# A change to a kernel

A Trainium2 kernel in raw Bass. Each change is traced through the code before it is run; then its result is given, and at the end why.

## The inputs

From the reference program:

~~~python
D_MODEL = 1024
BATCH = 1
SEQ = 512
DEPTH = 1
HEAD_DIM_A = 64
WIDTH_A = D_MODEL // 2
N_HEADS_A = WIDTH_A // HEAD_DIM_A
HEAD_DIM_B = 64
WIDTH_B = D_MODEL // 2
N_HEADS_B = WIDTH_B // HEAD_DIM_B
CONV_K = 5
CHUNK = 64
N_DIR = 2
N_GROUPS = 4
EXPERTS_PER_GROUP = 8
N_EXPERTS = N_GROUPS * EXPERTS_PER_GROUP
TOP_K = 2
D_EXPERT = D_MODEL // 4
N_MOD = 6
EPS = 1e-6
NEG_INF = -1e30
SPLIT_WIDTHS = (3 * WIDTH_A, WIDTH_A, 2 * N_DIR * N_HEADS_A,
                2 * WIDTH_B, WIDTH_B, WIDTH_B, 2 * N_DIR * N_HEADS_B, 2 * D_MODEL)
D_IN = sum(SPLIT_WIDTHS)
SPLIT_POINTS = tuple(sum(SPLIT_WIDTHS[: i + 1]) for i in range(len(SPLIT_WIDTHS) - 1))
DEPTH_2 = 2
MLA_HEADS = 4
QK_NOPE_DIM = 128
QK_ROPE_DIM = 64
QK_HEAD_DIM = QK_NOPE_DIM + QK_ROPE_DIM
V_HEAD_DIM = 128
Q_LORA_RANK = 256
KV_LORA_RANK = 128
ROPE_THETA = 10000.0
SB_HEADS = 4
SB_HEAD_DIM = 128
D_FF = 2816
CONV_WIDTH = 3
BLOCK_Q = 128
SUB = 16
N_SUB = BLOCK_Q // SUB
MLA_WIDTH = MLA_HEADS * V_HEAD_DIM
def setup_inputs(seed=0):
    out = dict(first_inputs(seed))
    for name, value in second_inputs(seed + 1).items():
        if name != "x":
            out[name + "_2"] = value
    return out
def setup_inputs(seed=0):
    import zlib
    import numpy as np
    out = dict(_drawn_inputs(seed))
    spreads = {}
    factors = {'ada_b': 5.421,
     'norm_mix_g': 8.0,
     'norm_ffn_g': 5.012,
     'gdn_norm_g': 8.0,
     'mlstm_i_bias': 31.403,
     'mlstm_f_bias': 2.734,
     'mlstm_norm_g': 8.0,
     'final_norm_g': 2.78,
     'g_norm1_2': 8.0,
     'b_in_2': 7.641,
     'g_q_lat_2': 8.0,
     'g_kv_lat_2': 8.0,
     'g_q_head_2': 8.0,
     'g_k_head_2': 8.0,
     'g_norm2_2': 6.512,
     'b_conv_2': 7.055}
    for name, (base, spread) in spreads.items():
        noise = np.random.default_rng([zlib.crc32(name.encode()), seed]).standard_normal(out[name].shape)
        drawn = base * np.exp(spread * noise) if base else spread * noise
        out[name] = __import__('jax').numpy.asarray(drawn.astype(out[name].dtype))
    for name, factor in factors.items():
        out[name] = (out[name] * factor).astype(out[name].dtype)
    return out
~~~

## The kernel

This version passes the check below. Parts that the changes do not touch are left out, as marked.

~~~python
from contextlib import ExitStack
import concourse.bass as bass
from concourse import mybir
ALU = mybir.AluOpType
ACT = mybir.ActivationFunctionType
F32 = mybir.dt.float32
I32 = mybir.dt.int32
U32 = mybir.dt.uint32
AX_X = mybir.AxisListType.X
P = 128
S = 512
NT = S // P
D = 1024
KC = D // P
EPS = 1e-6
NEG = -1e30
WA = 512
NH = 8
HD = 64
CH = 64
NMOD = 6 * KC
TAPS = 5
NE = 32
DE = 256
NG = 4
RING = 3
SLOT = KC * 512
LAYERS = 2
DFF = 2816
FT = DFF // P
MH = 4
NOPE, ROPE = 128, 64
# ... lines 33 to 35 left out
MASKS = ["ident", "ones", "cum0", "cum1", "blk64", "cinc", "coff",
         "ncaus", "nml0", "nml1", "trin", "negones", "sbneg", "sbpast", "rot", "iota"]
# ... lines 38 to 54 stand in the diff
    p, f = np.arange(P)[:, None], np.arange(P)[None, :]
    same = p // CH == f // CH
    hide = lambda keep: np.where(keep, 0.0, NEG)
    rot = np.zeros((P, P))
    for half in (0, ROPE):
        for m in range(half, half + ROPE // 2):
# ... lines 61 to 63 left out
    made = {
# ... lines 65 to 69 left out
def freq_array():
    import numpy as np
    half = ROPE // 2
    inv = (1.0 / (10000.0 ** (np.arange(half, dtype=np.float32) * np.float32(2.0 / ROPE)))).astype(np.float32)
    return np.concatenate([inv, inv, inv, inv])[:, None]
class Own:
    def __init__(self, eng, sem):
        self.eng, self.sem, self.n, self.reg, self.per = eng, sem, 0, None, 0
    def __call__(self, ins):
        self.n += 1
        ins.then_inc(self.sem, 1)
        self.eng.wait_ge(self.sem, self.n if self.reg is None else self.reg * self.per + self.n)
# ... lines 82 to 87 left out
def build(nc, a, hn_rows, idx_rows, y_rows, out):
    with ExitStack() as ctx:
        def sb(name, shape, dt=F32):
            return ctx.enter_context(nc.sbuf_tensor(name, shape, dt))
        def sem(name):
# ... lines 93 to 99 stand in the diff
        PACK = sb("PACK", [P, 3, P])
        VEC = sb("VEC", [P, 3, P])
        MOD = sb("MOD", [P, NMOD])
        GAIN = sb("GAIN", [P, 2, KC])
        CACT = sb("CACT", [P, 2, KC])
        MODL = sb("MODL", [P, LAYERS, NMOD])
        EPSC = sb("EPSC", [P, 4])
        GW = sb("GW", [P, KC, 64])
# ... lines 108 to 110 left out
        SQ = sb("SQ", [P, 2, S])
        RSTD = sb("RSTD", [P, S])
        TMP = sb("TMP", [P, 2, S])
        HBT = sb("HBT", [P, NT, S])
        COS, SIN = HBT[:, 0, :], HBT[:, 1, :]
        ROW = HBT[:, 2, :]
        CPAD = sb("CPAD", [P, 2 * (S + 4)])
# ... lines 118 to 122 left out
        PSALL = ctx.enter_context(nc.psum_tensor("PSALL", [P, 8, 512], F32))
        PS = [PSALL[:, i, :] for i in range(8)]
        def ar(off, *shape):
            n = 1
            for s in shape:
                n *= s
            assert off + n <= ARENA_N, (off, shape)
            v = AR[:, off:off + n]
            if len(shape) == 2:
                v = v.rearrange("p (a b) -> p a b", b=shape[1])
            elif len(shape) == 3:
                v = v.rearrange("p (a b c) -> p a b c", b=shape[1], c=shape[2])
            elif len(shape) == 4:
                v = v.rearrange("p (a b c d) -> p a b c d", b=shape[1], c=shape[2], d=shape[3])
            return v
        V_GMIX, V_GFFN, V_GFIN, V_ADAB, V_C, V_BCONV = 0, 8, 16, 24, 72, 80
        V2_ADAB, V2_G1, V2_G2, V2_GQL, V2_GKV, V2_C, V2_BIN, V2_GQH, V2_GKH = 0, 48, 56, 64, 66, 67, 75, 106, 108
        w_loaded = [sem(f"w_loaded{r}") for r in range(RING)]
        consts_in, pack_in, x_in = sem("consts_in"), sem("pack_in"), sem("x_in")
        pack_zero, pack1_in = sem("pack_zero"), sem("pack1_in")
        cols_done, cols_ready = sem("cols_done"), sem("cols_ready")
        filled = sem("filled")
        xt_done, h_ready = sem("xt_done"), sem("h_ready")
# ... lines 146 to 148 left out
        sq_ready, ss_done, rstd_ready, hn_ready = sem("sq_ready"), sem("ss_done"), sem("rstd_ready"), sem("hn_ready")
        proj_done, proj_taken = sem("proj_done"), sem("proj_taken")
# ... lines 151 to 158 stand in the diff
            sem("gd_raw"), sem("gd_spread"), sem("gd_dist"), sem("gd_decay"), sem("gd_lower"))
        gd_inv, gd_kg, gd_pass, gd_pass_out, gd_solved = (
# ... lines 161 to 173 left out
        ml_exps, ml_gate_t, ml_h, ml_masked, ml_out = sem("ml_exps"), sem("ml_gate_t"), sem("ml_h"), sem("ml_masked"), sem("ml_out")
        ml_prod, ml_scan, ml_st = sem("ml_prod"), sem("ml_scan"), sem("ml_st")
# ... lines 176 to 186 stand in the diff
        wt_done, wt_ready = sem("wt_done"), sem("wt_ready")
        hnt_done, hnt_copied, routed, ranked = (
# ... lines 189 to 193 left out
        gathered, y_written, u_loaded, d_loaded, u_chosen, d_chosen = (
            [sem(f"{n}{j}") for j in range(2)] for n in ("gathered", "y_written", "u_loaded", "d_loaded", "u_chosen", "d_chosen"))
        y_gathered = [sem(f"y_gathered{t}") for t in range(NT)]
        block = ctx.enter_context(nc.Block())
        def load(sp, n, it, parts, after):
            if after is not None:
                sp.wait_ge(*after)
            for dst, src in parts:
                sp.dma_start(dst, src).then_inc(w_loaded[n % RING], 32 // len(parts))
        def arrived(eng, n, it):
            v = n // RING * 32 + 32
            eng.wait_ge(w_loaded[n % RING], v if it is None else it[0] * (it[1] // RING * 32) + v)
        B1 = ADA_FIRST - 12
        def slot(n, kt=KC, cols=512):
            return W[n % RING][:, 0:kt * cols].rearrange("p (k n) -> p k n", n=cols)
# ... lines 209 to 214 left out
        def setup_loads_act(act):
            act.dma_start(MK[:, :, :].rearrange("p m f -> p (m f)"), a["masks"]).then_inc(pack1_in, 16)
            act.wait_ge(pack_zero, 1)
            for name, pk, r0, nr in PACK1:
                v = a[name]
                flat = {1: "(r c) -> r c", 2: "o (r c) -> (o r) c", 3: "o t (r c) -> (o t r) c"}[len(v.shape)]
                act.dma_start(PACK[r0:r0 + nr, pk, :], v.rearrange(flat, c=P)).then_inc(pack1_in, 16)
# ... lines 222 to 266 left out
        def ada_block_dve(dve, own, b, w, c):
# ... lines 268 to 271 left out
            for k in range(1, KC):
                ins = dve.scalar_tensor_tensor(acc, w[:, k, :], c[:, k:k + 1], acc, ALU.mult, ALU.add)
                own(ins) if k < KC - 1 else ins.then_inc(ada_acc, 1)
        def ada_block_pe(pe, b):
            pe.wait_ge(ada_acc, b + 1)
            bank, c0 = (5, 4 * b) if b < N_ADA else (7, 4 * (b - N_ADA))
# ... lines 278 to 288 left out
        def gain_dve(dve, own, j, g):
            c0 = (3 * j + 1) * KC
# ... lines 291 to 364 left out
        def group(pe, g, it, products, tiles_ready=None):
            for _ in group_steps(pe, g, it, products, tiles_ready):
                pass
# ... lines 368 to 373 left out
        def take(act, g, it):
            act.wait_ge(proj_done, (g if it is None else it[0] * it[1] + g) + 1)
            return PS[g % 4]
        def channel_products(w, m, rhs, kt=KC, width=P):
            return [(w[:, k, m * P:m * P + width], rhs[:, k, :]) for k in range(kt)]
        def token_products(w, t, lhs, kt=KC):
# ... lines 380 to 382 left out
        def merge_pe(pe, n0, g0, it, gi, left, right, beside=None):
# ... lines 384 to 408 left out
        def merge_dve(dve, own, q, g0, it, beside=None):
# ... lines 410 to 417 left out
        def residual_act(act, q, g0, it, gate, norm=None):
            for c in range(KC):
                if c >= 2:
                    act.wait_ge(res_added, q * KC + c - 1)
                b = take(act, g0 + c, it)
                act.activation(TMP[:, c % 2, :], b[:, :], ACT.Copy, scale=MOD[:, gate + c:gate + c + 1]
                               ).then_inc(proj_taken, 1)
                if norm is not None and c >= 2:
                    square_act(act, norm, c - 2)
            if norm is not None:
                for c in (KC - 2, KC - 1):
                    act.wait_ge(res_added, q * KC + c + 1)
                    square_act(act, norm, c)
        def residual_dve(dve, own, q, g0, it, beside=None):
            for c in range(KC):
                if beside:
                    beside(dve, own, c, True)
                v = g0 + c + 1
                dve.wait_ge(proj_taken, v if it is None else it[0] * it[1] + v)
                dve.tensor_tensor(H[:, c, :], H[:, c, :], TMP[:, c % 2, :], ALU.add).then_inc(res_added, 1)
        def out_pe(pe, q, n0, g0, it, gi, beside=None, norm=None):
# ... lines 439 to 457 left out
            def silu(m):
                act.wait_ge(conv_done, idx0 + m + 1)
                act.activation(dst[:, m, :], TMP[:, (idx0 + m) % 2, :], ACT.Silu).then_inc(conv_out, 1)
# ... lines 461 to 487 left out
        MD = SQ
        MLC = SM[:, 0:128].rearrange("p (d w t h) -> p d w t h", d=2, w=2, t=NT)
# ... lines 490 to 720 left out
        RAW, XINV, TMPB = ar(16384, 2, 32, 32), ar(18432, 2, 32, 32), ar(20480, 512)
# ... lines 722 to 725 left out
        KT, AT = (W[(B1 + n) % RING][:, :].rearrange("p (d b i) -> p d b i", d=2, i=HD) for n in (17, 18))
# ... lines 727 to 735 left out
        CD = CPAD[:, 576:640].rearrange("p (c d h) -> p c d h", c=8, d=2)
# ... lines 737 to 831 left out
        QUAD = [slice(32 * q, 32 * q + 32) for q in range(4)]
# ... lines 833 to 1215 left out
        def router_dve(dve, own):
# ... lines 1217 to 1288 left out
            made, chosen = PS[5][:, 0:MOE_SLOTS], PS[3][:, 0:OVERFLOW]
# ... lines 1290 to 1331 left out
                sp.dma_start(down_tile(s, x), expert_rows("w_down", 2 * ORDER[s] + x)).then_inc(d_loaded[s % 2], 16)
# ... lines 1333 to 1382 left out
                        pool.indirect_dma_start(down_tile(s + 1, x), None, any_expert_rows("w_down"), chosen_expert(s + 1, x),
                                                bounds_check=NE * P - 1, oob_is_err=False).then_inc(d_chosen[(s + 1) % 2], 16)
# ... lines 1385 to 1387 left out
        def moe_pe(pe):
# ... lines 1389 to 1396 left out
            def up(s):
# ... lines 1398 to 1415 left out
            def down(s):
# ... lines 1417 to 1494 left out
        def rope_tables_pool(pool):
            pool.wait_ge(merged, KC)
            pool.wait_ge(proj_done, 68)
            pool.dma_start(COS.bitcast(I32), a["positions_2"].to_broadcast([P, S])).then_inc(pos_in, 16)
        def rope_tables_dve(dve, own):
            dve.wait_ge(pos_in, 16)
            dve.wait_ge(consts_in, N_CONST)
            ang, k = TMP[:, 0, :], TMP[:, 1, :]
            dve.wait_ge(res_added, KC)
# ... lines 1504 to 1514 left out
            dve.sem_inc(rope_arg, 1)
# ... lines 1516 to 1519 left out
        QLAT, KVLAT, KROPE = ar(18944, 2, S), ar(19968, S), ar(20480, S)
# ... lines 1521 to 1523 left out
        QR, KR = ar(12288, MH // 2, S), ar(14336, MH, S)
# ... lines 1525 to 1528 left out
        GATE = [TMP[:, 0, :], TMP[:, 1, :], SQ[:, 0, :], SQ[:, 1, :], RSTD[:, :], GW[:, :, :].rearrange("p k n -> p (k n)"),
                HBT[:, 2, :], HBT[:, 3, :], CPAD[:, 0:S], CPAD[:, S:2 * S],
                KSB[:, 0, :], KSB[:, 1, :], KSB[:, 2, :], KSB[:, 3, :], VSB[:, 0, :], VSB[:, 1, :]]
        def past(tiles, j, c0=None, c1=S):
            at = (0, 512, 896, 1152)[j] - j * P
# ... lines 1534 to 1544 stand in the diff
        vec = lambda name, i=0: VEC[:, 0, V2[name] + i:V2[name] + i + 1]
        conv_col = lambda k, m: VEC[:, 1 + k // 2, 44 * (k % 2) + m:44 * (k % 2) + m + 1]
        conv_bias = lambda m: VEC[:, 2, 44 + m:44 + m + 1]
        lay = lambda L, w: w[bass.ds(L, 1)]
        def layer_pack_pool(pool, L):
            pool.wait_ge(cols_done, L * 3 + 3)
            def vrows(name, r0, c0, n):
                src = lay(L, a[name + "_2"])[:, c0:c0 + n * P].rearrange("o (r c) -> (o r) c", c=P)
                pool.dma_start(PACK[r0:r0 + n, 0, :], src).then_inc(pack_in, 16)
            def half(name, r0, c0):
                for at in (0, ROPE):
                    pool.dma_start(PACK[r0:r0 + 1, 0, at:at + ROPE], lay(L, a[name + "_2"])[:, c0:c0 + ROPE]).then_inc(pack_in, 16)
# ... lines 1557 to 1564 left out
            for name, r0 in (("g_q_head", V2["gq"]), ("g_k_head", V2["gk"])):
                vrows(name, r0, 0, 1)
                half(name, r0 + 1, NOPE)
            for k in range(3):
                src = lay(L, a["w_conv_2"])[:, k, :].rearrange("o (r c) -> (o r) c", c=P)
# ... lines 1570 to 1586 stand in the diff
            arrived(pe, LB + 12, (L, L_BLOCKS))
            w = slot(LB + 12, cols=448)
            for m in range(4):
                if m < 3:
                    group(pe, LG + GL["lat"] + m, (L, L_GROUPS), channel_products(w, m, HN),
                          (hn_ready, L * 16 + 3 * KC) if m == 0 else None)
# ... lines 1593 to 1595 left out
        def lat_proj_act(act, L):
            gi = (L, L_GROUPS)
            act.wait_ge(vec_ready, L + 1)
            dst = [QLAT[:, 0, :], QLAT[:, 1, :], KVLAT, KROPE]
            for m in range(4):
                act.activation(dst[m], take(act, LG + m, gi)[:, :], ACT.Identity, bias=vec("b_lat", m)).then_inc(proj_taken, 1)
        def sb_proj_steps(pe, L):
            it, gi = (L, L_BLOCKS), (L, L_GROUPS)
# ... lines 1604 to 1613 left out
        def sb_proj_act(act, L, i):
            b = take(act, LG + sbg(i), (L, L_GROUPS))
            m = i % 4
            if i < 4:
                act.activation(QSB[:, m, :], b[:, :], ACT.Identity, scale=SB_SCALE, bias=SMB[:, m:m + 1]).then_inc(proj_taken, 1)
            elif i < 8:
                act.activation(KSB[:, m, :], b[:, :], ACT.Identity, bias=vec("b_ksb", m)).then_inc(proj_taken, 1)
            else:
                act.activation(VSB[:, m, :], b[:, :], ACT.Copy).then_inc(proj_taken, 1)
# ... lines 1623 to 1626 left out
        def gate_steps(pe, L):
            it, gi = (L, L_BLOCKS), (L, L_GROUPS)
# ... lines 1629 to 1632 left out
                yield from group_steps(pe, LG + GL["gate"] + i, gi, channel_products(slot(n), m, HN), bank=6 + i % 2, ahead=1)
# ... lines 1634 to 1639 left out
        def sb_pe(pe, L, beside):
# ... lines 1641 to 1649 left out
            def sums(h):
                sp = SPB[h % 2]
                for j in SUM_ORDER:
                    pe.wait_ge(sb_sp, L * 16 + (4 * h + NT - j))
                    add = lambda l, r, o, last: pe.matmul(tri(h % 2, j)[:, o - j * P:o - j * P + r.shape[-1]], l, r, start=False, stop=last,
                                                          skip_group_check=True)
# ... lines 1656 to 1685 left out
        def sb_act(act, own, L):
# ... lines 1687 to 1695 left out
            def weights(h):
                for j in SUM_ORDER:
                    act.wait_ge(sb_r, L * 16 + (4 * h + SUMMED[j]))
                    act.activation(past(ATT[h % 2], j), tri(h % 2, j), ACT.Exp).then_inc(sb_a, 1)
            def result(h):
                act.wait_ge(sb_y, L * 4 + (h + 1))
                act.activation(YS[:, h, :], PS[3 * (h % 2)][:, :], ACT.Copy).then_inc(sb_out, 1)
# ... lines 1703 to 1714 left out
        def sb_dve(dve, own, L):
            def absolute(h):
                for j in reversed(range(NT)):
# ... lines 1718 to 1720 left out
                    dve.scalar_tensor_tensor(past(ATT[h % 2], j), positive, 2.0, z, ALU.mult, ALU.subtract
                                             ).then_inc(sb_abs, 1)
            def softplus(h):
                for j in reversed(range(NT)):
# ... lines 1725 to 1727 left out
                    sd = past(SPB[h % 2], j, c1=(j + 1) * P)
                    dve.tensor_tensor(sd, sd, mask["sbpast"], ALU.mult).then_inc(sb_sp, 1)
            for pair in (0, 2):
# ... lines 1731 to 1737 stand in the diff
                for h in (pair, pair + 1):
                    softplus(h)
        def latent_act(act, own, L):
            act.wait_ge(ss_done, L * 16 + 4 * KC)
            for x, src in enumerate((QLAT[:, 0, :], QLAT[:, 1, :], KVLAT)):
                act.wait_ge(proj_taken, L * L_GROUPS + (LG + x + 1))
                if x == 2:
                    act.wait_ge(lat_ss, L * 2 + 1)
                act.activation(SQ[:, x % 2, :], src, ACT.Square).then_inc(lat_sq, 1)
# ... lines 1747 to 1762 left out
        def heads_proj_pe(pe, L):
            it, gi = (L, L_BLOCKS), (L, L_GROUPS)
# ... lines 1765 to 1780 left out
        def heads_proj_act(act, L):
            gi = (L, L_GROUPS)
# ... lines 1783 to 1824 left out
        def heads_norm_dve(dve, own, L):
# ... lines 1826 to 1845 left out
            for i in range(2 * MH):
# ... lines 1847 to 1853 left out
                if i < MH:
                    ins = dve.scalar_tensor_tensor(QR[at, h // 2, :], QR[at, h // 2, :], vec("gq_rope")[at], r[at], ALU.mult, ALU.mult)
                else:
                    if i == MH:
                        dve.wait_ge(hd_done, L * 3 + 1)
                    ins = dve.scalar_tensor_tensor(KR[:, h, :], KROPE, mask["blk64"][:, at.start:at.start + 1], r, ALU.mult, ALU.mult)
# ... lines 1860 to 1922 left out
        def branch_pe(pe, L):
            it, gi = (L, L_BLOCKS), (L, L_GROUPS)
# ... lines 1925 to 1934 left out
        def branch_act(act, L):
            act.wait_ge(proj_taken, L * L_GROUPS + (LG + GL["branch"]))
            for c in range(KC):
                for b in range(2):
                    tile, at = gate_tiles(c)[b], V2["b_gate"] + 8 * b + c
                    ins = act.activation(tile, tile, ACT.Sigmoid, bias=VEC[:, 0, at:at + 1])
                ins.then_inc(gate_open, 1)
        def branch_dve(dve, L):
            for c in range(KC):
                dve.wait_ge(gate_open, L * KC + (c + 1))
                for b in range(2):
                    g, tile = LG + GL["branch"] + 2 * c + b, gate_tiles(c)[b]
                    dve.wait_ge(proj_done, L * L_GROUPS + (g + 1))
                    dve.tensor_tensor(tile, tile, PS[g % 4][:, :], ALU.mult).then_inc(proj_taken, 1)
                dve.wait_ge(proj_taken, L * L_GROUPS + (LG + GL["branch"] + 2 * c + 2))
                dve.tensor_tensor(YT[1][:, c, :], *gate_tiles(c), ALU.add).then_inc(merged, 1)
        def mla_dve(dve, own, L):
            for h in range(MH):
# ... lines 1953 to 1957 left out
                for t in range(NT):
                    n, i = (t + 1) * P, 4 * h + t
                    dve.wait_ge(la_e, L * 16 + (i + 1))
# ... lines 1961 to 2030 stand in the diff
            for t in range(NT):
                for hf in range(2):
# ... lines 2033 to 2044 stand in the diff
                return [(slot(n), rows(a["ada_w"][0], 512 * n, 512))]
# ... lines 2046 to 2048 left out
            if j in cols:
                return [(slot(n), rows(w, cols[j], 512))]
# ... lines 2051 to 2061 left out
        def layer_parts(L, j):
            n = LB + j
            def rows2(name, c0, cols, r0=0, r1=None):
                w = a[name + "_2"]
                v = w[bass.ds(L, 1), r0:r1 if r1 else w.shape[1], c0:c0 + cols]
                return v.rearrange("o (k p) n -> p (o k) n", p=P)
# ... lines 2068 to 2071 left out
            if j == 14:
                r = W[n % RING]
                return [(r[:, 0:1536].rearrange("p (k n) -> p k n", k=2), rows2("w_uq", 0, 768)),
                        (r[:, 1536:2560].rearrange("p (k n) -> p k n", k=1), rows2("w_ukv", 0, 1024))]
            if j < 21:
                hf, b = divmod(j - 17, 2)
                return [(slot(n), rows2("w_in", 1984 + 1024 * b + 512 * hf, 512))]
            if j < 23:
                hf = j - 21
                return [(W[n % RING][:, 2048 * x:2048 * x + 2048].rearrange("p (k n) -> p k n", n=512), rows2(name, 512 * hf, 512))
# ... lines 2082 to 2104 stand in the diff
                if n == 1:
                    sp.wait_ge(pack1_in, N_PACK1)
                    sp.dma_start(X[:, :, :], a["x"].rearrange("b (t p) d -> p (b t) d", p=P)).then_inc(x_in, 16)
                load(sp, n, None, block1_parts(n), block1_after(n - RING) if n >= RING else None)
            moe_sp(sp)
# ... lines 2110 to 2116 stand in the diff
        def _(pool):
            setup_pool(pool)
            gdn_fill_pool(pool)
            gdn_pool(pool, Own(pool, pool_own))
            ada_late_pool(pool)
            rope_tables_pool(pool)
# ... lines 2123 to 2128 stand in the diff
            pe.wait_ge(h_ready, KC)
            for b in range(ADA_FIRST):
# ... lines 2131 to 2145 left out
            pe.wait_ge(proj_taken, 18)
# ... lines 2147 to 2159 left out
            pe.wait_ge(ch_copied, 8)
            merge_pe(pe, B1 + 20, 36, None, None, OTV, HBT, ada_late_pe)
# ... lines 2162 to 2168 stand in the diff
                it, gi = (L, L_BLOCKS), (L, L_GROUPS)
                layer_pack_pe(pe, L)
# ... lines 2171 to 2190 left out
        def _(act):
# ... lines 2192 to 2195 left out
            act.wait_ge(h_ready, KC)
            norm_act(act, own, 0)
            for t in range(NT):
                act.activation(GT[:, t, :], take(act, t, None)[:, 0:64], ACT.Copy).then_inc(proj_taken, 1)
# ... lines 2200 to 2203 left out
            for t in range(NT):
                act.activation(BO[:, t, :], take(act, 28 + t, None)[:, :], ACT.Sigmoid).then_inc(proj_taken, 1)
# ... lines 2206 to 2216 left out
            act.wait_ge(res_added, KC)
# ... lines 2218 to 2223 left out
            with act.Fori(0, LAYERS) as L:
                gi = (L, L_GROUPS)
                own.enter(L, ACT_LAYER)
                act.wait_ge(hn_ready, 3 * KC)
                act.wait_ge(res_added, L * 16 + 8)
# ... lines 2229 to 2236 left out
                mla_act(act, L, taken)
                branch_act(act, L)
# ... lines 2239 to 2245 stand in the diff
        def _(dve):
            own = Own(dve, dve_own)
            ada_first_dve(dve, own)
            gain_dve(dve, own, 0, VEC[:, 0, V_GMIX:V_GMIX + KC])
# ... lines 2250 to 2265 left out
            with dve.Fori(0, LAYERS) as L:
                it, gi = (L, L_BLOCKS), (L, L_GROUPS)
# ... lines 2268 to 2278 left out
                branch_dve(dve, L)
# ... lines 2280 to 2286 stand in the diff
    import concourse.bacc as _bacc
# ... lines 2288 to 2302 left out
~~~

## The check

Each version is built for the chip and then run in the instruction-level simulator with its race detector on. The run must end, and the outputs must be finite and agree with the reference within bounds. A version can fail by a data race, a semaphore race, a deadlock, NaN or inf, wrong values, a read of memory that it has not written, or a refusal by the build. The simulator fills memory that was never written with NaN and refuses most reads of bytes that still belong to an earlier tile. The race detector takes semaphore waits and drains, with what follows from them, as order. Queue order serves between TensorE's matmuls and transposes, except in the row-tile case below; on another engine it does not order a compute instruction's write after an earlier compute instruction's read, whatever the distance. It also counts as data races, when nothing orders them, two engines on one PSUM bank and 32-partition quadrant, reads included; two matmuls from different row tiles of one tiling mode into one bank and quadrant; and two Pool instructions in which different Q7 cores both read or both write the same 16 partitions, the cores being counted from each operand's start partition. A wait on an engine's compute instruction covers its earlier compute instructions. Most reads of SBUF or PSUM bytes last written under another tensor's name are refused, padding included.

## Change 1, to the kernel above

~~~diff
--- before.py
+++ after.py
@@ -38,17 +38,17 @@
 N_ADA = NMOD * P // 512
 ADA_FIRST = 4 * D // 1024
 B1_BLOCKS = ADA_FIRST + 2 + 1 + 1 + 3 + 1 + 6 + 2
-L_BLOCKS = 4 + 1 + 6 + 2 + 11 + 6
+L_BLOCKS = 4 + 1 + 6 + 2 + 11
 ADA_LATE = N_ADA - ADA_FIRST + LAYERS * N_ADA
 HROWS = 64
 OVERFLOW = 16
 MOE_SLOTS = (NE + OVERFLOW) // 2
 MOE_AT = B1_BLOCKS
-L_AT = B1_BLOCKS
+L_AT = B1_BLOCKS + 1
 ORDER = [s for i in range(MOE_SLOTS // 3) for s in (2 * i, 2 * i + 1, NE // 2 + i)]
 B1_GROUPS = 4 + 8 + 4 + 4 + 12 + 4 + 32 + 8 + 4
-L_GROUPS = 4 + 4 + 2 + 4 + 4 + 12 + 16 + 16 + 8 + 2 * FT + 8
-DVE_LAYER = 189
+L_GROUPS = 4 + 4 + 2 + 4 + 4 + 12 + 16 + 16 + 8
+DVE_LAYER = 212
 ACT_LAYER = 28
 def masks_array():
     import numpy as np
@@ -93,7 +93,8 @@
             return ctx.enter_context(nc.semaphore(name))
         H = sb("H", [P, KC, S])
         HN = sb("HN", [P, KC, S])
-        W = [sb(f"W{r}", [P, SLOT]) for r in range(RING)]
+        WALL = sb("W", [P, RING * SLOT])
+        W = [WALL[:, SLOT * r:SLOT * r + SLOT] for r in range(RING)]
         MK = sb("MK", [P, len(MASKS), P])
         mask = {n: MK[:, i, :] for i, n in enumerate(MASKS)}
         ident, ones = mask["ident"], mask["ones"]
@@ -151,8 +152,10 @@
         merged, res_added, gate_open = sem("merged"), sem("res_added"), sem("gate_open")
         dve_own, act_own, pool_own = sem("dve_own"), sem("act_own"), sem("pool_own")
         conv_done, conv_out = sem("conv_done"), sem("conv_out")
-        down_part, sb_abs = sem("down_part"), sem("sb_abs")
+        sb_abs = sem("sb_abs")
         ff_conv, ff_pad, ff_ready, ff_silu = sem("ff_conv"), sem("ff_pad"), sem("ff_ready"), sem("ff_silu")
+        ff_made, ff_kept, ff_joined = sem("ff_made"), sem("ff_kept"), sem("ff_joined")
+        ff_wsum, ff_xsum = sem("ff_wsum"), sem("ff_xsum")
         gd_intra, gd_kv, gd_o, gd_read = sem("gd_intra"), sem("gd_kv"), sem("gd_o"), sem("gd_read")
         gd_query, gd_query_out, gd_added = sem("gd_query"), sem("gd_query_out"), sem("gd_added")
         gd_raw, gd_spread, gd_dist, gd_decay, gd_lower = (
@@ -176,11 +179,10 @@
         var_ready, var_rstd = sem("var_ready"), sem("var_rstd")
         moe_act, moe_add, moe_down = sem("moe_act"), sem("moe_add"), sem("moe_down")
         moe_up = sem("moe_up")
-        out_ready, out_t, out_written = sem("out_ready"), sem("out_t"), sem("out_written")
+        out_written = sem("out_written")
         pos_in = sem("pos_in")
         rope_arg, rope_ready = sem("rope_arg"), sem("rope_ready")
         route_arg, route_exp = sem("route_arg"), sem("route_exp")
-        row_in = sem("row_in")
         sb_a, sb_ln, sb_out, sb_r, sb_sp = sem("sb_a"), sem("sb_ln"), sem("sb_out"), sem("sb_r"), sem("sb_sp")
         sb_y, sb_z = sem("sb_y"), sem("sb_z")
         tok_copied, tok_done = sem("tok_copied"), sem("tok_done")
@@ -1534,11 +1536,26 @@
             return tiles[:, at + (j * P if c0 is None else c0):at + c1]
         NMX, PSUM_ = SM[:, 0:16], SM[:, 16:32]
         FF, FP, FA = ar(0, FT, S), ar(11264, 4, S + 2), ar(13320, 4, S)
+        HALF_S = S // 2
+        LEFT, RIGHT = slice(0, HALF_S), slice(HALF_S, S)
+        UNITS_D, DK = KC // 2, FT // 2
+        FF_PAIRS = FT + UNITS_D
+        MADE_CREDIT, D_LOADED = 14, 32 * (NE // 4)
+        XSUM = ar(15368, 4, KC // 2, HALF_S)
+        WSUM = [[HBT[:, 2, :], HBT[:, 3, :], GW[:, :, :].rearrange("p k n -> p (k n)")],
+                [ar(19464, S), ar(19976, S), ar(20488, S)]]
+        KEPT = [SQ[:, :, :].rearrange("p a (b c) -> p (a b) c", c=HALF_S),
+                CPAD[:, 0:4 * HALF_S].rearrange("p (b c) -> p b c", c=HALF_S)]
+        UNIT = [WALL[:, 0:FT * 256].rearrange("p (k n) -> p k n", n=256),
+                WALL[:, RING * SLOT - FT * 256:RING * SLOT].rearrange("p (k n) -> p k n", n=256)]
+        DSUM = [ar(11264, DK, HALF_S), ar(14080, DK, HALF_S), ar(16896, DK, HALF_S)]
+        HN_FLAT = HN[:, :, :].rearrange("p k n -> p (k n)")
+        DWSUM = [HN_FLAT[:, 0:DK * P], HN_FLAT[:, DK * P:2 * DK * P], ar(19712, DK * P)]
         V2 = {"g_norm1": 48, "g_norm2": 56, "g_q_lat": 64, "g_kv_lat": 66, "b_lat": 75, "b_rope": 78,
               "b_qsb": 79, "b_ksb": 83, "b_gate": 87, "gq": 103, "gq_rope": 104, "gk": 105, "gk_rope": 106}
         LB = L_AT - 12
         LG = B1_GROUPS
-        GL = {"lat": 0, "qn": 5, "qr": 9, "kn": 11, "vm": 15, "gate": 30, "branch": 46, "out": 62, "up": 70, "down": 114}
+        GL = {"lat": 0, "qn": 5, "qr": 9, "kn": 11, "vm": 15, "gate": 30, "branch": 46, "out": 62}
         BESIDE = 6
         def sbg(i):
             return 4 if i == 0 else 18 + i
@@ -1570,17 +1587,16 @@
                 pool.dma_start(PACK[44 * (k % 2):44 * (k % 2) + 44, 1 + k // 2, :], src).then_inc(pack_in, 16)
             pool.dma_start(PACK[44:88, 2, :], lay(L, a["b_conv_2"]).rearrange("o (r c) -> (o r) c", c=P)).then_inc(pack_in, 16)
             pool.wait_ge(res_added, L * 16 + 8)
-            pool.dma_start(ROW, lay(L, a["b_in_2"])[:, 1472:1984].to_broadcast([P, WA])).then_inc(row_in, 16)
+            pool.dma_start(ROW, lay(L, a["b_in_2"])[:, 1472:1984].to_broadcast([P, WA])).then_inc(pos_in, 16)
         N_PACK2 = 16 * 19
-        PACK_BANKS = [4, 5, 7]
         def layer_pack_pe(pe, L):
             pe.wait_ge(pack_in, L * N_PACK2 + N_PACK2)
             for k in range(3):
-                pe.transpose(PS[PACK_BANKS[k]][:, 0:P], PACK[:, k, :], ident).then_inc(cols_done, 1)
+                pe.transpose(PS[3][:, k * P:(k + 1) * P], PACK[:, k, :], ident).then_inc(cols_done, 1)
         def layer_pack_act(act, own, L):
             for k in range(3):
                 act.wait_ge(cols_done, L * 3 + (3 + k + 1))
-                act.activation(VEC[:, k, :], PS[PACK_BANKS[k]][:, 0:P], ACT.Copy).then_inc(cols_ready, 1)
+                act.activation(VEC[:, k, :], PS[3][:, k * P:(k + 1) * P], ACT.Copy).then_inc(cols_ready, 1)
             act.wait_ge(cols_ready, L * 3 + 6)
             act.activation(SMB, VEC[:, 0, V2["b_qsb"]:V2["b_qsb"] + 4], ACT.Copy, scale=SB_SCALE).then_inc(vec_ready, 1)
         def lat_proj_pe(pe, L):
@@ -1731,7 +1747,7 @@
                 for h in (pair, pair + 1):
                     absolute(h)
                 if pair == 0:
-                    dve.wait_ge(row_in, L * 16 + 16)
+                    dve.wait_ge(pos_in, L * 16 + 32)
                     dve.wait_ge(proj_taken, L * L_GROUPS + (LG + sbg(11) + 1))
                     for t in range(NT):
                         dve.tensor_tensor(VSB[:, t, :], VSB[:, t, :], ROW, ALU.add)
@@ -1961,70 +1977,226 @@
                     own(dve.reciprocal(PSUM_[:, i:i + 1], PSUM_[:, i:i + 1]))
                     p = PX[:, t % 2, 0:n]
                     dve.tensor_scalar(p, p, PSUM_[:, i:i + 1], None, ALU.mult).then_inc(la_p, 1)
+        def made(L, f, n):
+            return L * (7 * FF_PAIRS) + (7 * f + n + MADE_CREDIT)
+        def kept(L, f, n):
+            return L * (5 * FT + 4 * UNITS_D) + (5 * min(f, FT) + 4 * max(f - FT, 0) + n)
+        def joined(L, f, n):
+            return L * (3 * FT + 4 * UNITS_D) + (3 * min(f, FT) + 4 * max(f - FT, 0) + n)
+        def regions(f):
+            return [PS[i][:, LEFT] for i in ((0, 1, 2), (4, 5, 7))[f % 2]]
+        def quarters(w, c0, c1):
+            return [[w[:, e::2, c:c + P] for e in range(2)] for c in (c0, c1)]
+        def pair_weights(p):
+            b, m = divmod(p, 2)
+            return quarters(slot(LB + 25 + b), m * P, 256 + m * P)
+        def unit_weights(u):
+            return quarters(UNIT[u % 2], 0, P)
+        def summed_weights(buffers, a):
+            s1, s2, s4 = (t.rearrange("p (k n) -> p k n", n=P) for t in buffers)
+            return s1, s2, a[1][0], s4
+        def pair_sums(p):
+            return summed_weights(WSUM[p % 2], pair_weights(p))
+        def unit_sums(u):
+            return summed_weights(DWSUM, unit_weights(u))
+        def weight_sums_pool(pool, a, sums, done, base):
+            s1, s2, s3, s4 = sums
+            pool.tensor_tensor(s1, a[1][0], a[1][1], ALU.add).then_inc(done, 1)
+            pool.wait_ge(done, base + 1)
+            pool.tensor_tensor(s2, s1, a[0][0], ALU.subtract).then_inc(done, 1)
+            pool.tensor_tensor(s3, a[0][0], a[1][0], ALU.subtract).then_inc(done, 1)
+            pool.wait_ge(done, base + 2)
+            pool.tensor_tensor(s4, a[0][1], s2, ALU.subtract).then_inc(done, 1)
+        def up_pool(pool, L):
+            def weights(p):
+                if p % 2 == 0:
+                    arrived(pool, LB + 25 + p // 2, (L, L_BLOCKS))
+                if p >= 2:
+                    pool.wait_ge(ff_made, made(L, p - 2, 6))
+                weight_sums_pool(pool, pair_weights(p), pair_sums(p), ff_wsum, L * (4 * FF_PAIRS) + 4 * p)
+            pool.wait_ge(merged, L * KC + 2 * KC)
+            weights(0)
+            weights(1)
+            for j in range(KC // 2):
+                d1, d2, d3, d4 = (XSUM[:, i, j, :] for i in range(4))
+                b1, b2 = HN[:, 2 * j, :], HN[:, 2 * j + 1, :]
+                base = L * 16 + 4 * j
+                pool.wait_ge(hn_ready, L * 16 + (4 * KC + 2 * j + 1))
+                pool.tensor_tensor(d1, b1[:, RIGHT], b1[:, LEFT], ALU.subtract).then_inc(ff_xsum, 1)
+                pool.wait_ge(hn_ready, L * 16 + (4 * KC + 2 * j + 2))
+                pool.tensor_tensor(d3, b2[:, RIGHT], b1[:, RIGHT], ALU.subtract).then_inc(ff_xsum, 1)
+                pool.wait_ge(ff_xsum, base + 1)
+                pool.tensor_tensor(d2, b2[:, RIGHT], d1, ALU.subtract).then_inc(ff_xsum, 1)
+                pool.wait_ge(ff_xsum, base + 3)
+                pool.tensor_tensor(d4, b2[:, LEFT], d2, ALU.subtract).then_inc(ff_xsum, 1)
+            for p in range(2, FT):
+                weights(p)
+        def down_pool(pool, L):
+            for u in range(UNITS_D):
+                pool.wait_ge(d_loaded[u % 2], L * 64 + (D_LOADED + 32 * (u // 2) + 32))
+                pool.wait_ge(ff_made, made(L, FT + u - 1, 6))
+                weight_sums_pool(pool, unit_weights(u), unit_sums(u), ff_wsum, L * (4 * FF_PAIRS) + 4 * (FT + u))
+        def pair_pe(pe, L, f, a, sums, x, done, base):
+            u, v, c = regions(f)
+            s1, s2, s3, s4 = sums
+            b11, b21, b22, d1, d2, d3, d4 = x
+            def product(o, w, moving, fresh):
+                n = w.shape[1]
+                for j in range(n):
+                    if f == 0 and moving is b11:
+                        pe.wait_ge(hn_ready, L * 16 + (4 * KC + 2 * j + 1))
+                    mm = pe.matmul(o, w[:, j, :], moving[:, j, :], start=(fresh and j == 0), stop=(j == n - 1), skip_group_check=True)
+                mm.then_inc(ff_made, 1)
+            if f >= 2:
+                if f - 2 < FT:
+                    pe.wait_ge(ff_kept, kept(L, f - 2, 5))
+                else:
+                    pe.wait_ge(ff_joined, joined(L, f - 2, 4))
+            product(u, a[0][0], b11, True)
+            if f >= 2:
+                pe.wait_ge(ff_joined, joined(L, f - 2, 3))
+            if f == 0:
+                pe.wait_ge(ff_xsum, L * 16 + 13)
+            pe.wait_ge(done, base + 1)
+            product(v, s1, d1, True)
+            if f == 0:
+                pe.wait_ge(ff_xsum, L * 16 + 15)
+            if f == FT:
+                pe.wait_ge(ff_ready, L * (FT + 3) + FT + 1)
+            pe.wait_ge(done, base + 2)
+            pe.wait_ge(ff_kept, kept(L, f, 1))
+            product(u, s2, d2, False)
+            if f == 0:
+                pe.wait_ge(hn_ready, L * 16 + 5 * KC)
+            product(c, a[0][1], b21, True)
+            if f == 0:
+                pe.wait_ge(ff_xsum, L * 16 + 16)
+            if f == FT:
+                pe.wait_ge(ff_ready, L * (FT + 3) + FT + 3)
+            pe.wait_ge(done, base + 3)
+            pe.wait_ge(ff_kept, kept(L, f, 3))
+            product(u, s3, d3, False)
+            pe.wait_ge(done, base + 4)
+            pe.wait_ge(ff_kept, kept(L, f, 2))
+            product(v, s4, b22, False)
+            pe.wait_ge(ff_kept, kept(L, f, 4))
+            product(u, a[1][1], d4, False)
         def up_pe(pe, L):
-            for b in range(FT // 2):
-                n = LB + 25 + b
-                arrived(pe, n, (L, L_BLOCKS))
-                for m in range(2):
-                    for x in range(2):
-                        group(pe, LG + GL["up"] + 4 * b + 2 * m + x, (L, L_GROUPS), channel_products(slot(n), 2 * x + m, HN),
-                              (hn_ready, L * 16 + 4 * KC) if b + m + x == 0 else None)
+            even, odd = HN[:, 0::2, :], HN[:, 1::2, :]
+            x = (even[:, :, LEFT], odd[:, :, LEFT], odd[:, :, RIGHT], *(XSUM[:, i, :, :] for i in range(4)))
+            for p in range(FT):
+                if p % 2 == 0:
+                    arrived(pe, LB + 25 + p // 2, (L, L_BLOCKS))
+                pair_pe(pe, L, p, pair_weights(p), pair_sums(p), x, ff_wsum, L * (4 * FF_PAIRS) + 4 * p)
+        def down_pe(pe, L):
+            even, odd = FF[:, 0::2, :], FF[:, 1::2, :]
+            x = (even[:, :, LEFT], odd[:, :, LEFT], odd[:, :, RIGHT], even[:, :, RIGHT], *DSUM)
+            pe.wait_ge(ff_ready, L * (FT + 3) + FT - 1)
+            for u in range(UNITS_D):
+                pe.wait_ge(d_loaded[u % 2], L * 64 + (D_LOADED + 32 * (u // 2) + 32))
+                pair_pe(pe, L, FT + u, unit_weights(u), unit_sums(u), x, ff_wsum, L * (4 * FF_PAIRS) + 4 * (FT + u))
+        def pair_act(act, L, f, between=None):
+            u, v, c = regions(f)
+            p1, p5, u2, u3 = (KEPT[f % 2][:, i, :] for i in range(4))
+            act.wait_ge(ff_made, made(L, f, 1))
+            if f >= 2:
+                act.wait_ge(ff_joined, joined(L, f - 2, 3))
+            act.activation(p1, u, ACT.Copy).then_inc(ff_kept, 1)
+            act.wait_ge(ff_made, made(L, f, 2))
+            act.activation(p5, v, ACT.Copy).then_inc(ff_kept, 1)
+            if between is not None:
+                between()
+            act.wait_ge(ff_made, made(L, f, 3))
+            act.activation(u2, u, ACT.Copy).then_inc(ff_kept, 1)
+            act.wait_ge(ff_made, made(L, f, 5))
+            act.activation(u3, u, ACT.Copy).then_inc(ff_kept, 1)
         def up_act(act, L):
             def silu(p):
-                act.wait_ge(ff_conv, L * 44 + (2 * p + 1))
+                act.wait_ge(ff_conv, L * (2 * FT) + (2 * p + 1))
                 fa = FA[:, 2 * (p % 2), :]
                 act.activation(fa, fa, ACT.Silu, bias=conv_bias(p)).then_inc(ff_silu, 1)
             act.activation(FP[:, :, 0:2], EPSC[:, 3:4].unsqueeze(2).to_broadcast([P, 4, 2]), ACT.Copy).then_inc(ff_pad, 1)
             for p in range(FT):
-                for x in range(2):
-                    b = take(act, LG + GL["up"] + 2 * p + x, (L, L_GROUPS))
-                    if p >= 2:
-                        act.wait_ge(ff_conv, L * 44 + (2 * (p - 2) + x + 1))
-                    act.activation(FP[:, 2 * (p % 2) + x, 2:S + 2], b[:, :], ACT.Copy).then_inc(proj_taken, 1)
-                if p >= 1:
-                    silu(p - 1)
+                pair_act(act, L, p, (lambda: silu(p - 1)) if p >= 1 else None)
+                act.wait_ge(ff_made, made(L, p, 7))
+                if p >= 2:
+                    act.wait_ge(ff_conv, L * (2 * FT) + (2 * (p - 2) + 2))
+                act.activation(FP[:, 2 * (p % 2) + 1, 2:2 + HALF_S], regions(p)[0], ACT.Copy).then_inc(ff_kept, 1)
             silu(FT - 1)
+        def down_act(act, L):
+            for f in range(FT, FF_PAIRS):
+                pair_act(act, L, f)
         def up_dve(dve, own, L):
             def product(p):
-                dve.wait_ge(ff_silu, L * 22 + (p + 1))
-                dve.wait_ge(ff_conv, L * 44 + (2 * p + 2))
+                dve.wait_ge(ff_silu, L * FT + (p + 1))
+                dve.wait_ge(ff_conv, L * (2 * FT) + (2 * p + 2))
                 i = 2 * (p % 2)
-                dve.scalar_tensor_tensor(FF[:, p, :], FA[:, i + 1, :], conv_bias(FT + p), FA[:, i, :], ALU.add, ALU.mult
-                                         ).then_inc(ff_ready, 1)
+                ins = dve.scalar_tensor_tensor(FF[:, p, :], FA[:, i + 1, :], conv_bias(FT + p), FA[:, i, :], ALU.add, ALU.mult)
+                if p % 2 == 1:
+                    ins.then_inc(ff_ready, 1)
+                else:
+                    own(ins)
+                    dve.tensor_tensor(FF[:, p, RIGHT], FF[:, p, RIGHT], FF[:, p, LEFT], ALU.subtract).then_inc(ff_ready, 1)
+            def join(p):
+                u, v, c = regions(p)
+                p1, p5, u2, u3 = (KEPT[p % 2][:, i, :] for i in range(4))
+                a_, v_ = FP[:, 2 * (p % 2), 2:S + 2], FP[:, 2 * (p % 2) + 1, 2:S + 2]
+                dve.wait_ge(ff_kept, kept(L, p, 1))
+                dve.wait_ge(ff_made, made(L, p, 4))
+                dve.tensor_tensor(a_[:, LEFT], p1, c, ALU.add).then_inc(ff_joined, 1)
+                dve.wait_ge(ff_kept, kept(L, p, 4))
+                dve.tensor_tensor(v_[:, RIGHT], u3, p5, ALU.add).then_inc(ff_joined, 1)
+                dve.wait_ge(ff_made, made(L, p, 6))
+                dve.tensor_tensor(a_[:, RIGHT], u2, v, ALU.add).then_inc(ff_joined, 1)
             dve.wait_ge(ff_pad, L + 1)
             for p in range(FT):
-                if p >= 2:
-                    dve.wait_ge(ff_ready, L * 22 + (p - 1))
+                if p >= 1:
+                    product(p - 1)
+                join(p)
                 for x in range(2):
-                    dve.wait_ge(proj_taken, L * L_GROUPS + (LG + GL["up"] + 2 * p + x + 1))
+                    if x == 0:
+                        dve.wait_ge(ff_joined, joined(L, p, 3))
+                    else:
+                        dve.wait_ge(ff_kept, kept(L, p, 5))
                     i = 2 * (p % 2) + x
                     acc, src = FA[:, i, :], FP[:, i, :]
                     own(dve.tensor_scalar(acc, src[:, 0:S], conv_col(0, FT * x + p), None, ALU.mult))
                     own(dve.scalar_tensor_tensor(acc, src[:, 1:S + 1], conv_col(1, FT * x + p), acc, ALU.mult, ALU.add))
                     dve.scalar_tensor_tensor(acc, src[:, 2:S + 2], conv_col(2, FT * x + p), acc, ALU.mult, ALU.add).then_inc(ff_conv, 1)
-                if p >= 1:
-                    product(p - 1)
             product(FT - 1)
-        DOWN_K = [(0, 8), (8, 16), (16, FT)]
-        PART_CREDIT = 4
-        def down_pe(pe, L):
-            for hf in range(2):
-                for kc, (k0, k1) in enumerate(DOWN_K):
-                    n = LB + 36 + 3 * hf + kc
-                    arrived(pe, n, (L, L_BLOCKS))
-                    pe.wait_ge(ff_ready, L * 22 + k1)
-                    w = slot(n, kt=k1 - k0)
-                    for m in range(4):
-                        g = LG + GL["down"] + 4 * hf + m
-                        if kc == 0:
-                            pe.wait_ge(proj_taken, L * L_GROUPS + (g - 3))
-                        for k in range(k0, k1):
-                            mm = pe.matmul(PS[g % 4][:, :], w[:, k - k0, m * P:(m + 1) * P], FF[:, k, :],
-                                           start=(k == 0), stop=(k == FT - 1))
-                        if kc == 2:
-                            mm.then_inc(proj_done, 1)
-                        elif m == 3:
-                            mm.then_inc(down_part, 1)
+        def down_dve(dve, own, L):
+            even, odd = FF[:, 0::2, :], FF[:, 1::2, :]
+            d1, d2, d3, d4 = even[:, :, RIGHT], *DSUM
+            dve.wait_ge(ff_ready, L * (FT + 3) + FT)
+            dve.tensor_tensor(d2, odd[:, :, RIGHT], d1, ALU.subtract).then_inc(ff_ready, 1)
+            dve.wait_ge(ff_ready, L * (FT + 3) + FT + 1)
+            dve.wait_ge(ff_made, made(L, FT - 1, 7))
+            dve.tensor_tensor(d3, d2, even[:, :, LEFT], ALU.subtract).then_inc(ff_ready, 1)
+            dve.tensor_tensor(d4, odd[:, :, LEFT], d2, ALU.subtract).then_inc(ff_ready, 1)
+            for f in range(FT, FF_PAIRS):
+                u, v, c = regions(f)
+                p1, p5, u2, u3 = (KEPT[f % 2][:, i, :] for i in range(4))
+                c0 = 2 * (f - FT)
+                gate = [MOD[:, 5 * KC + c0 + i:5 * KC + c0 + i + 1] for i in range(2)]
+                h = [H[:, c0 + i, :] for i in range(2)]
+                def onto(i, half, part):
+                    dve.scalar_tensor_tensor(h[i][:, half], part, gate[i], h[i][:, half], ALU.mult, ALU.add).then_inc(ff_joined, 1)
+                dve.wait_ge(ff_kept, kept(L, f, 1))
+                dve.wait_ge(ff_made, made(L, f, 4))
+                own(dve.tensor_tensor(p1, p1, c, ALU.add))
+                onto(0, LEFT, p1)
+                dve.wait_ge(ff_kept, kept(L, f, 4))
+                own(dve.tensor_tensor(u3, u3, p5, ALU.add))
+                onto(1, RIGHT, u3)
+                dve.wait_ge(ff_made, made(L, f, 6))
+                own(dve.tensor_tensor(u2, u2, v, ALU.add))
+                onto(0, RIGHT, u2)
+                dve.wait_ge(ff_joined, joined(L, f, 3))
+                dve.sem_inc(res_added, 1)
+                dve.wait_ge(ff_made, made(L, f, 7))
+                onto(1, LEFT, u)
+                dve.wait_ge(ff_joined, joined(L, f, 4))
+                dve.sem_inc(res_added, 1)
         OUTB = ar(0, NT, D)
         def output_pe(pe):
             pe.wait_ge(res_added, (1 + 2 * LAYERS) * KC)
@@ -2033,12 +2205,12 @@
                     for j in range(4):
                         mm = pe.transpose(PS[(2 * t + hf) % 8][:, j * P:(j + 1) * P],
                                           H[:, 4 * hf + j, t * P:(t + 1) * P], ident)
-                    mm.then_inc(out_t, 1)
+                    mm.then_inc(xt_done, 1)
         def output_act(act):
             for t in range(NT):
                 for hf in range(2):
-                    act.wait_ge(out_t, 2 * t + hf + 1)
-                    act.activation(OUTB[:, t, hf * 512:(hf + 1) * 512], PS[(2 * t + hf) % 8][:, :], ACT.Copy).then_inc(out_ready, 1)
+                    act.wait_ge(xt_done, KC + 2 * t + hf + 1)
+                    act.activation(OUTB[:, t, hf * 512:(hf + 1) * 512], PS[(2 * t + hf) % 8][:, :], ACT.Copy).then_inc(h_ready, 1)
         def block1_parts(n):
             w = a["w_in"][0]
             if n < ADA_FIRST:
@@ -2082,23 +2254,21 @@
                         for x, name in ((0, "w_branch_mla"), (1, "w_branch_sb"))]
             if j < 25:
                 return [(slot(n), rows2("w_out", 512 * (j - 23), 512))]
-            if j < 36:
-                b = j - 25
-                return [(slot(n)[:, :, 256 * x:256 * x + 256], rows2("w_up", DFF * x + 256 * b, 256)) for x in range(2)]
-            hf, kc = divmod(j - 36, 3)
-            k0, k1 = DOWN_K[kc]
-            return [(slot(n, kt=k1 - k0), rows2("w_down", 512 * hf, 512, k0 * P, k1 * P))]
+            b = j - 25
+            return [(slot(n)[:, :, 256 * x:256 * x + 256], rows2("w_up", DFF * x + 256 * b, 256)) for x in range(2)]
         LAYER_END = {12: 3, 13: sbg(3), 14: 18, 15: sbg(7), 16: sbg(11), 17: 33, 18: 37, 19: 41, 20: 45, 21: 53, 22: 61, 23: 65, 24: 69}
-        LAYER_END.update({25 + b: 70 + 4 * b + 3 for b in range(11)})
-        LAYER_END.update({38: 117, 41: 121})
         def layer_after(L, j):
             j -= RING
             if j < 12:
-                return (proj_done, L * L_GROUPS + LG) if j == 11 else (down_part, L * 4 + (j - 6))
+                return ff_made, made(L, 0, 0) - (7 if j == 9 else 0)
             if j in LAYER_END:
                 return proj_done, L * L_GROUPS + (LG + LAYER_END[j] + 1)
-            hf, kc = divmod(j - 36, 3)
-            return down_part, L * 4 + (2 * hf + kc + 1 + PART_CREDIT)
+            return ff_made, made(L, 2 * (j - 25) + 2, 0)
+        def unit_load(sp, L, u):
+            sp.wait_ge(ff_made, made(L, (FT - 2, FT, FT + 1, FT + 2)[u], 0))
+            w = a["w_down_2"][bass.ds(L, 1), :, 256 * u:256 * u + 256].rearrange("o (k p) n -> p (o k) n", p=P)
+            for k in (slice(0, DK), slice(DK, FT)):
+                sp.dma_start(UNIT[u % 2][:, k, :], w[:, k, :]).then_inc(d_loaded[u % 2], 16)
         @block.sync
         def _(sp):
             for n in range(B1_BLOCKS):
@@ -2110,7 +2280,9 @@
             with sp.Fori(0, LAYERS) as L:
                 for j in range(12, 12 + L_BLOCKS):
                     load(sp, LB + j, None, layer_parts(L, j), layer_after(L, j))
-            sp.wait_ge(out_ready, 2 * NT)
+                for u in range(UNITS_D):
+                    unit_load(sp, L, u)
+            sp.wait_ge(h_ready, KC + 2 * NT)
             sp.dma_start(out.rearrange("b (t p) d -> p (b t) d", p=P), OUTB[:, :, :]).then_inc(out_written, 16)
             sp.wait_ge(out_written, 16)
         @block.gpsimd
@@ -2123,6 +2295,8 @@
             moe_pool(pool)
             with pool.Fori(0, LAYERS) as L:
                 layer_pack_pool(pool, L)
+                up_pool(pool, L)
+                down_pool(pool, L)
         @block.tensor
         def _(pe):
             setup_pe(pe)
@@ -2162,7 +2336,8 @@
             out_pe(pe, 0, B1 + 26, 68, None, None, ada_late_pe)
             norm_pe(pe, 1)
             router_pe(pe)
-            pe.sem_inc(down_part, PART_CREDIT)
+            pe.sem_inc(ff_made, MADE_CREDIT)
+            pe.sem_inc(w_loaded[B1_BLOCKS % RING], 32)
             moe_pe(pe)
             norm_pe(pe, 2)
             with pe.Fori(0, LAYERS) as L:
@@ -2239,7 +2414,7 @@
                 residual_act(act, L * 2 + 1, LG + GL["out"], gi, 2 * KC, norm=L * 2 + 4)
                 rstd_act(act, own, L * 2 + 4)
                 up_act(act, L)
-                residual_act(act, L * 2 + 2, LG + GL["down"], gi, 5 * KC)
+                down_act(act, L)
             own.leave(LAYERS)
             output_act(act)
         @block.vector
@@ -2280,7 +2455,7 @@
                 residual_dve(dve, own, L * 2 + 1, LG + GL["out"], gi)
                 norm_dve(dve, own, L * 2 + 4, 1)
                 up_dve(dve, own, L)
-                residual_dve(dve, own, L * 2 + 2, LG + GL["down"], gi)
+                down_dve(dve, own, L)
             own.leave(LAYERS)
 def kernel(**inputs):
     import numpy as _np
~~~

### Trace

1. Hunks in order.
- Constants: `L_BLOCKS` 30→24, `L_GROUPS` 122→70, `L_AT = B1_BLOCKS + 1`, `DVE_LAYER` 212.
- `W` becomes three views of `WALL`.
- Semaphores: `down_part`, `out_ready`, `out_t`, `row_in` go; `ff_made`, `ff_kept`, `ff_joined`, `ff_wsum`, `ff_xsum` come.
- New views `XSUM`, `WSUM`, `KEPT`, `UNIT`, `DSUM`, `DWSUM`.
- `ROW` load counts on `pos_in`; pack transposes all go into `PS[3]`.
- `sb_dve` waits on `pos_in`.
- Up and down projections become seven-product pairs on Pool, PE, ACT, DVE, banks (0,1,2)/(4,5,7).
- Output reuses `xt_done`, `h_ready`.
- SP: `layer_after`, `unit_load` on `d_loaded`.
- Engine bodies call the new functions; PE credits `ff_made` 14 and one `w_loaded` 32.

2. Ring constants. `NMOD`=48, `N_ADA`=12, `ADA_FIRST`=4, `B1_BLOCKS`=4+16=20, `L_AT`=21, `LB`=9. Layer blocks n=21..44. Block 20 is skipped, slot 2; the credit goes to `w_loaded[20 % 3]`=slot 2, so block 23 expects 7·32+32=256 = 7 real loads (n=2..20 would be 7, six real plus the credit) plus its own. Per layer 24//3·32=256 = 8 loads per slot. Counts agree.

3. `own` count. Added: 11 even p in `product`, 3×4=12 in `down_dve`; the 4 per p in the conv stay. 189+23=212. Agrees.

4. `pos_in`: positions 16, then `ROW` 16 per layer; wait L·16+32. `pool.wait_ge(res_added, L*16+8)` precedes the `ROW` load, and DVE raises those counts; for L=0 the value 8 does not by itself follow `dve.wait_ge(pos_in, 16)`. Could that wait be met by either DMA? Pool runs `moe_pool` between them, and its waits on DVE are left out. Not decidable.

5. Pack bank. PE issues three transposes into `PS[3][:, 0:128]`, `[128:256]`, `[256:384]`, back to back, after only `pe.wait_ge(pack_in, ...)`. ACT for k=0: `act.wait_ge(cols_done, L*3 + (3 + k + 1))` = 4 at L=0, met by the first transpose alone, then it reads `PS[3][:, 0:128]` on all 128 partitions. Is that read ordered against transposes k=1 and k=2? They write the same bank, all four quadrants. PE waits on no `cols_ready` between them; ACT waits for 5 and 6 only before its later copies. Before the change the three used banks 4, 5, 7. The Trainium skill, "PSUM — Partial Sum Buffer", states that a TensorE write and a ScalarE read on one bank and quadrant collide even at disjoint columns.

6. Does an earlier ACT wait cover all three transposes? ACT's loop begins with `hn_ready` 3·KC and `res_added` L·16+8; these come from DVE. The lines where `layer_pack_act` is called (2229–2236) and the PE lines after `layer_pack_pe` are left out. PE runs `norm_pe(pe, 2)`, enters the loop and does `layer_pack_pe` first. A covering wait would have to prove the third transpose complete, for instance by that transpose's own increment or a later PE matmul's, directly or through another engine. `vec_ready` is raised at the end of `layer_pack_act`, and `lat_proj_act` waits on it on the same engine, so the pack copy comes before the first projection `take`. `g_norm1` lives in `VEC` at 48, so the layer norm's scaling depends on it as well. On the printed lines the copy k=0 is unordered with transposes 1 and 2, and copy k=1 with transpose 2: a bank conflict in the first instructions of layer 0. A wait on `ss_done` for the layer norm placed before the pack copy would close it; no printed line shows one.

7. Pair pipeline, f=0, L=0. `made(0,f,n)`=7f+n+14. u=`PS[0]`, v=`PS[1]`, c=`PS[2]`. Product 1 into u; ACT waits 15, copies p1 (kept 1). Product 3 onto u waits kept 1; ACT copies u2 after made 3 (kept 3); product 5 waits kept 3; u3 after made 5 (kept 4); product 7 waits kept 4; product 6 onto v waits kept 2. DVE reads c after made 4 and v after made 6; it never touches u in the up phase. For f = 2 to 23 product 1 waits kept(f−2,5), the last ACT read of u; for f≥2 v and c are rewritten after joined(f−2,3). Each bank has one user at a time. `start=False` products find bits set by their own bank's first product.

8. Algebra. With B12−B11=d1, d2=B22−d1, d3=B22−B12, d4=B21−d2. s1=A21+A22, s2=s1−A11, s3=A11−A21, s4=A12−s2. u2=P1+s2·d2; u3=u2+s3·d3; C11=P1+A12·B21; C12=u2+P5+s4·B22; C22=u3+P5; C21=u3+A22·d4, since d4 is the negated T4. This matches Winograd's form. In the down phase d3 = d2 − B11 = B22−B12. Agrees. s3 overwrites `a[1][0]` after the wait on base+1; s2 reads `a[0][0]` only.

9. `KEPT` reuse. ACT at f≥2 waits joined(f−2,3). For f=24 joined(22,3)=66+3 covers the three `onto` reads; p5 is read by an `own`ed add earlier. At f=22, `KEPT[0]` follows joined(20,3). Down f=24 product 1 waits joined(22,4), the DVE read of u. Closed.

10. `FP`/`FA`. `join(p)` writes `FP` rows last read by DVE conv of p−2; `product(p-1)` precedes it and waits `ff_conv` 2(p−1)+2, covering those reads. Conv p writes `FA` read by product(p−2): `own` or later waits on `ff_joined`, a later DVE instruction, cover it. ACT's write of the value row waits `ff_conv` 2(p−2)+2.

11. Down overlays. `DSUM[0]` 11264..14080 overlaps `FP`, `FA`; written after `ff_ready` FT, which covers all DVE work, with silu and kept covered by earlier waits. `DSUM[1..2]` 14080..19712 overlap `XSUM` 15368..19464 and `WSUM[1][0]`; written after made(21,7). `DWSUM` in `HN` and 19712..21120: Pool waits made(21,6)at u=0; `HN` is last read by product 6 (b22); `WSUM[1]` s4 likewise. For u≥1 made(FT+u−1,6) covers s4's reader. The arena end 21120 against `ARENA_N` is left out; `KROPE` and `TMPB` end at 20992, and `WSUM[1][2]` ends at 21000, so a build assertion is possible but cannot be formed.

12. Unit loads. `UNIT[0]` is 0..5632 (slots 0,1); `UNIT[1]` 6656..12288 (slots 1,2). Last up blocks: b=10 is n=44, slot 2; b=9 slot 1; b=8 slot 0. u=0 waits made(20,0): pairs through 19 done, slots 0,1 free. u=1 waits pair 21 done. u=2,3 wait for units 0,1. Next layer j=12 (slot 0, after `j -= RING` gives 9) waits made(L,0,0)−7: unit 2 complete; the others wait for unit 3. At L=0 these are 7 and 14, met by the credit, raised before `moe_pe`, as the old credit was. `D_LOADED`=256 depends on left-out MoE lines.

13. Output: `xt_done` and `h_ready` offsets of KC fit `wait_ge(h_ready, KC)`. `res_added` gains 8 per down phase, as before.

14. Weighing. The Strassen part is consistent in counts, order and algebra. The one fault on the printed lines is step 5: ACT reading bank 3 while PE's remaining pack transposes write it, with no ordering wait, met at the start of layer 0 and detected on any schedule. The arena bound and the `pos_in` sharing are open on unseen lines only. The forecast is a PSUM bank data race.

Verdict before the run: it fails with a data race (chance of passing: 22 in 100).

### Result

The version failed with a data race.

~~~text
PsumBankConflict: PSUM bank conflict (core 0): Activation READ(PSALL) and the earlier PE WRITE(PSALL) both use PSUM bank 3, partitions 0-31, and nothing orders them: the earlier instruction is PE instruction #3107 and engine Activation is only synchronized with PE instructions through #3105.
Prior Instruction I-5376 :  PE Matmult out=[dt.float32@PSALL_set+1792:[[4096, 128], [1, 128]]] in=[dt.float32@MK_set:[[2048, 128], [1, 128]], dt.float32@PACK_set+256:[[384, 128], [1, 128]]] start_tensor_calc=True stop_tensor_calc=True is_transpose=True tile_size=(128, 128) tile_position=(0, 0)  update:S[cols_done]++1
Current Instruction I-9174 : ACT Activation wait:S[cols_done]>=R[Activation_tmp_9171] out=[dt.float32@VEC_set:[[384, 128], [1, 128]]] in=[dt.float32@PSALL_set+1536:[[4096, 128], [1, 128]], 0, 1, 0] func=ActivationFunctionType.Copy  update:S[cols_ready]++1
~~~

## Trying a fix

Step 5 found it. `Activation READ(PSALL)` at offset 1536 is copy k=0; `PE Matmult` #3107 at 1792 is transpose k=2, and #3105 is k=0. Waiting for all three keeps bank 3, since banks 4, 5 and 7 now serve the odd pairs.

~~~diff
--- before.py
+++ after.py
@@ -1596,5 +1596,5 @@
         def layer_pack_act(act, own, L):
             for k in range(3):
-                act.wait_ge(cols_done, L * 3 + (3 + k + 1))
+                act.wait_ge(cols_done, L * 3 + 6)
                 act.activation(VEC[:, k, :], PS[3][:, k * P:(k + 1) * P], ACT.Copy).then_inc(cols_ready, 1)
             act.wait_ge(cols_ready, L * 3 + 6)
~~~

Setup raises `cols_done` to 3 and each layer adds 3, so `L * 3 + 6` is the third transpose. No copy then overlaps a write to bank 3, and no transpose waits on ACT, so no deadlock follows. Left open: the fourth latent group also writes bank 3 and must follow the copies through left-out waits, and the shared `pos_in` and later pair code have not yet run. These leave moderate risk. Chance of passing: 72 in 100.

The patched version passed the check.

The run confirms that waiting for all three transposes closes the conflict, and that the pair code, the `pos_in` sharing and the arena bound pass this check; the patched version was not run on a chip. The patch cures the fault. It keeps bank 3 and gives up the overlap of the first two copies with the later transposes. Three separate banks, as before the change, would be another place to mend, if banks free at both layers are found.

## Why change 1 failed

By the check and the Trainium skill, "PSUM — Partial Sum Buffer", accesses of two engines to one bank and quadrant must be ordered even at disjoint columns. Before the change `PACK_BANKS` gave each transpose its own bank, so a wait for that transpose alone was enough. A chip can be harmed too: by that page an overlap raises `PSUM_COLLISION` and the reader mostly gets wrong data (not run).

The trace in hindsight. The forecast was right. Step 5 decided it, and step 6 placed it at the start of layer 0. Step 2 is false in "7 real loads": slot 2 receives n=2, 5, 8, 11, 14, 17, six loads, so 256 = 6·32 + 32 credit + 32 own. Steps 4, 6, 11 and 12 rested on left-out lines. The message settles step 6: no earlier ACT wait covered the later transposes. The run also settles the arena bound of step 11, since the build accepted the offsets. The patched version keeps the `pos_in` sharing and `D_LOADED` unchanged, so the check objects to neither. No second fault showed.

To carry over. When a change packs several TensorE outputs that had their own PSUM banks into column ranges of one bank, check that each read by another engine is ordered against every write into that bank on the same quadrants: either the read waits for the write, or the write waits for the read. A per-tile wait that was enough across banks is no longer enough alone.
